# A change to a kernel

A Trainium2 kernel in raw Bass. Each change is traced through the code before it is run; then its result is given, and at the end why.

## The inputs

From the reference program:

~~~python
D_MODEL = 1024
BATCH = 1
SEQ = 512
DEPTH = 1
CHUNK = 64
EPS = 1e-6
NEG_INF = -1e30
CONV_CH = 512
CONV_K = 31
N_Q_HEADS = 8
N_KV_HEADS = 2
HEAD_DIM = 64
Q_GROUP = N_Q_HEADS // N_KV_HEADS
ATTN_WIDTH = N_Q_HEADS * HEAD_DIM
KV_WIDTH = N_KV_HEADS * HEAD_DIM
WINDOW = 128
WINDOW_CHUNKS = WINDOW // CHUNK
BAND = WINDOW_CHUNKS * CHUNK
N_BRANCH = 2
OFF_CONV = 0
OFF_Q = OFF_CONV + 2 * CONV_CH
OFF_K = OFF_Q + ATTN_WIDTH
OFF_V = OFF_K + KV_WIDTH
OFF_GATE = OFF_V + KV_WIDTH
IN_COLS = OFF_GATE + N_BRANCH * D_MODEL
PEER_HEADS = 8
PEER_NKEYS = 128
PEER_N = PEER_NKEYS * PEER_NKEYS
PEER_QDIM = 256
PEER_HALF = PEER_QDIM // 2
PEER_TOPK = 16
PEER_BLOCK = 128
N_MOD = 6
kernel_name = "hybrid_conv_swa_peer_block"
_drawn_inputs = setup_inputs
def setup_inputs(seed: int = 0) -> dict:
    key = jax.random.key(seed)
    ks = jax.random.split(key, 24)
    f32 = jnp.float32
    nrm = lambda k, shape, sc: jax.random.normal(k, shape, f32) * sc
    return {
        "x": nrm(ks[0], (BATCH, SEQ, D_MODEL), 1.0),
        "c": nrm(ks[1], (BATCH, D_MODEL), 1.0),
        "w_ada": nrm(ks[2], (DEPTH, D_MODEL, N_MOD * D_MODEL), D_MODEL ** -0.5),
        "b_ada": nrm(ks[3], (DEPTH, N_MOD * D_MODEL), 0.02),
        "g_norm1": 1.0 + nrm(ks[4], (DEPTH, D_MODEL), 0.02),
        "w_in": nrm(ks[5], (DEPTH, D_MODEL, IN_COLS), D_MODEL ** -0.5),
        "w_dw": nrm(ks[6], (DEPTH, CONV_K, CONV_CH), CONV_K ** -0.5),
        "b_dw": nrm(ks[7], (DEPTH, CONV_CH), 0.02),
        "ln_g": 1.0 + nrm(ks[8], (DEPTH, CONV_CH), 0.02),
        "ln_b": nrm(ks[9], (DEPTH, CONV_CH), 0.02),
        "w_conv_out": nrm(ks[10], (DEPTH, CONV_CH, D_MODEL), CONV_CH ** -0.5),
        "w_attn_out": nrm(ks[11], (DEPTH, ATTN_WIDTH, D_MODEL), ATTN_WIDTH ** -0.5),
        "attn_sinks": nrm(ks[12], (DEPTH, N_Q_HEADS), 0.5),
        "w_out": nrm(ks[13], (DEPTH, D_MODEL, D_MODEL), D_MODEL ** -0.5),
        "g_norm2": 1.0 + nrm(ks[14], (DEPTH, D_MODEL), 0.02),
        "w_pq": nrm(ks[15], (DEPTH, D_MODEL, PEER_HEADS * PEER_QDIM), D_MODEL ** -0.5),
        "sub_keys": nrm(ks[16], (DEPTH, PEER_HEADS, 2, PEER_NKEYS, PEER_HALF), PEER_HALF ** -0.5),
        "peer_u": nrm(ks[17], (DEPTH, PEER_N, D_MODEL), D_MODEL ** -0.5),
        "peer_v": nrm(ks[18], (DEPTH, PEER_N, D_MODEL), PEER_TOPK ** -0.5),
        "g_final": 1.0 + nrm(ks[19], (D_MODEL,), 0.02),
    }
def setup_inputs(seed=0):
    import zlib
    import numpy as np
    out = dict(_drawn_inputs(seed))
    spreads = {}
    factors = {'b_ada': 2.745,
     'g_norm1': 5.462,
     'b_dw': 6.081,
     'ln_g': 27.589,
     'ln_b': 27.118,
     'attn_sinks': 8.0,
     'g_norm2': 16.569,
     'g_final': 7.839}
    for name, (base, spread) in spreads.items():
        noise = np.random.default_rng([zlib.crc32(name.encode()), seed]).standard_normal(out[name].shape)
        drawn = base * np.exp(spread * noise) if base else spread * noise
        out[name] = jnp.asarray(drawn.astype(out[name].dtype))
    for name, factor in factors.items():
        out[name] = (out[name] * factor).astype(out[name].dtype)
    return out
~~~

## The kernel

This version passes the check below. Parts that the changes do not touch are left out, as marked.

~~~python
import math
import numpy as np
import concourse.bass as bass
from concourse import mybir
from contextlib import ExitStack
P = 128
D = 1024
T = 512
KT = D // P
TB = T // P
CT = 4
TAPS = 31
HEADS = 8
HD = 64
PAIRS = HEADS // 2
KEYS = 256
PH = 8
NK = 128
TOPK = 16
SLOTS = PH * TOPK
ROWBUF = 8
EPS = 1e-6
DB = TB - 1
DT = DB * P
XT = NK
HT = 32
PIECES = DT // HT
PRING = 3
EARLY = XT // 8
BODY = 16
LATE = BODY - BODY // 8
TURNS = XT // BODY
R_CONV, R_GATE, R_PROJ, R_WOUT, R_PQ, ROUNDS = 0, 1, 3, 4, 5, 7
MODS = 6
CAND = 65
N_RMS1 = 0
N_CONV = 1
N_QKV = N_CONV + 2 * CT
N_LN = N_QKV + 6
N_PROJ = N_LN + 2
N_WOUT = N_PROJ + 2 * KT
N_RMS2 = N_WOUT + KT
N_PQ = N_RMS2 + 1
N_TOK = N_PQ + 2 * PH
N_G2 = N_TOK + 2 * TB + 2
N_LIST = N_G2 + 2
BANKS = 4
def build(nc, stream, wada, wqkv, skT, xT, cols, rows, biasd, identd, puT, pu, pv, gmat, hsave, out):
    f32, f32r, i32, u32 = mybir.dt.float32, mybir.dt.float32r, mybir.dt.int32, mybir.dt.uint32
    ALU, ACT, AX = mybir.AluOpType, mybir.ActivationFunctionType, mybir.AxisListType
    NEG = -3.0e38
    with ExitStack() as ctx:
        def sb(name, shape, dt=f32):
            return ctx.enter_context(nc.sbuf_tensor(name, shape, dt))
        def sem(name):
            return ctx.enter_context(nc.semaphore(name))
        big = sb("big", [P, 4 * D * 4])
        wring = big[:, 0:8 * D].rearrange("p (s j k c) -> p s j k c", s=4, j=2, k=KT)
        hT = big[:, 8 * D:12 * D].rearrange("p (k t) -> p k t", k=KT)
        nT = big[:, 12 * D:16 * D].rearrange("p (k t) -> p k t", k=KT)
# ... lines 61 to 69 left out
        ones = sb("ones", [P, P])
        eps = sb("eps", [P, 1])
        cond = sb("cond", [P, KT])
        mod = sb("mod", [P, 6 * KT])
        coef = sb("coef", [P, 2, KT])
# ... lines 75 to 77 left out
        attnT = sb("attnT", [P, PAIRS, T])
# ... lines 79 to 102 left out
        gates = front.enter_context(nc.sbuf_tensor("gates", [P, 2 * KT, T], f32))
        PADT = T + TAPS - 1
        WORK = CT * PADT + CT * T + 2 * T + PAIRS * T + T
        W = front.enter_context(nc.sbuf_tensor("work", [P, WORK], f32))
# ... lines 107 to 113 left out
        o0 += PAIRS * T
        kT = W[:, o0:o0 + T]
        front.close()
        macc = gates[:, 0:2 * MODS, :].rearrange("p (q a) t -> p q (a t)", q=MODS)
        xs = sb("xs", [P, 2, KT, DT], f32r)
        As = sb("As", [P, 2, 2, DT], f32r)
        Us = sb("Us", [P, 2, 2, D], f32r)
        Vs = sb("Vs", [P, 2, 2, D], f32r)
        b_ada, g1, g2 = colv[:, 0:48], colv[:, 48:56], colv[:, 56:64]
# ... lines 123 to 126 left out
        Q = mid[:, :]
# ... lines 128 to 159 left out
        gel = att[:, 8 * DT:10 * DT].rearrange("p (s t) -> p s t", s=2)
        ps = ctx.enter_context(nc.psum_tensor("ps", [P, 8, 512], f32))
        PT_B, O_B = ps[:, 6, :], ps[:, 7, :]
        MOD = ps[:, 7, 0:6 * KT]
        small_here = sem("small_here")
        x_here = sem("x_here")
        qkvw_here = sem("qkvw_here")
        late_here = sem("late_here")
        out_done = [sem(f"out_done{e}") for e in range(2)]
        w_here = [sem(f"w_here{s}") for s in range(4)]
        pair_begun = sem("pair_begun")
        ada_here = [sem(f"ada_here{e}") for e in range(4)]
        ada_used, macc_ready = sem("ada_used"), sem("macc_ready")
        consts = sem("consts")
        cond_ready = sem("cond_ready")
        tile_done = sem("tile_done")
        bank_free = [sem(f"bank_free{b}") for b in range(BANKS)]
        mod_done = sem("mod_done")
        mod_ready = sem("mod_ready")
        sq_ready, sq_used = sem("sq_ready"), sem("sq_used")
        scaled = sem("scaled")
        n_ready = sem("n_ready")
        gate_done, gate_taken = sem("gate_done"), sem("gate_taken")
        gates_ready = sem("gates_ready")
        s_done, s_biased = sem("s_done"), sem("s_biased")
        nmx_ready, exp_done, p_ready = sem("nmx_ready"), sem("exp_done"), sem("p_ready")
        pt_done, pt_ready = sem("pt_done"), sem("pt_ready")
        o_done, o_ready = sem("o_done"), sem("o_ready")
        dve_step = sem("dve_step")
        dve_turn = sem("dve_turn")
        y_ready, yc_ready, yn_ready, silu_ready = sem("y_ready"), sem("yc_ready"), sem("yn_ready"), sem("silu_ready")
        merged = sem("merged")
        sc_done, sc_ready, sc_free = sem("sc_done"), sem("sc_ready"), sem("sc_free")
        pos_ready, sel_free = sem("pos_ready"), sem("sel_free")
        pool_step = sem("pool_step")
        sm_in, sm_exp = sem("sm_in"), sem("sm_exp")
# ... lines 196 to 210 left out
        y_sum, y_sq, y_std, y_out = sem("y_sum"), sem("y_sq"), sem("y_std"), sem("y_out")
        def freed(eng, n):
            eng.wait_ge(bank_free[n % BANKS], n // BANKS + 1)
        block = ctx.enter_context(nc.Block())
        @block.sync
        def _(sp):
            sp.dma_start(colv[:, :], cols).then_inc(small_here, 16)
            def load_round(r, wait):
                for s in range(4):
                    if wait:
                        sp.wait_ge(pair_begun, r * 4 + s - 2)
                    sp.dma_start(wring[:, s, :, :, :].rearrange("p a b c -> p (a b c)"),
                                 stream[bass.ds(r * 4 + s, 1), :, :].rearrange("a p f -> (a p) f")
                                 ).then_inc(w_here[s], 16)
            def load_ada(g, wait):
                for e in range(4):
                    if wait:
                        sp.wait_ge(ada_used, g * 4 + e - 3)
                    sp.dma_start(aring[:, e, :], wada[bass.ds(g * 4 + e, 1), :, :].rearrange("a p f -> (a p) f")
                                 ).then_inc(ada_here[e], 16)
# ... lines 231 to 248 left out
            def load_u(n, e):
                sp.dma_start(uraw[:, e, :], puT[bass.ds(n, 1), :, :].rearrange("a p f -> (a p) f")
                             ).then_inc(u_here[e], 16)
            for n in range(2):
                load_u(n, n)
            def piece_to_dram(r, k):
                sp.wait_ge(g_taken, r * 24 + 8 * (k + 1) + 4)
                sp.dma_start(gmat[bass.ds(r * PRING + k, 1), :, :].rearrange("a p f -> (a p) f"),
                             piece[:, k, :, :].rearrange("p i t -> p (i t)")).then_inc(piece_out[k], 16)
# ... lines 258 to 263 left out
            def load_v(g, e):
                sp.wait_ge(vlo_ready, g * BODY + 2 * e + 2)
                sp.dma_start(vraw[:, e % 2, :, :],
                             pv[bass.ds((g * BODY + 2 * e) * P, 2 * P), :].rearrange("(a p) f -> p a f", p=P)
                             ).then_inc(v_here[e % 2], 16)
            def load_g(g, q):
                sp.wait_ge(a_ready, g * BODY + 4 * q + 4)
                sp.dma_start(graw[:, q % 2, :, :, :].rearrange("p h a t -> p h (a t)"),
                             gmat[:, :, bass.ds((g * BODY + 4 * q) * HT, 4 * HT)].rearrange("h p f -> p h f")
                             ).then_inc(g_here[q % 2], 16)
            def load_turn(g, last=False):
                i = 0
                for e in range(BODY // 2):
                    if e % 2 == 0:
                        load_g(g, e // 2)
                    load_v(g, e)
                    for _ in range(1 if e % 4 == 3 else 2):
                        if not (last and i >= LATE - 2):
                            sp.wait_ge(ulo_ready, g * LATE + i + 1)
                            load_u(g * LATE + (EARLY + 2 + i), i % 2)
                        i += 1
# ... lines 285 to 298 left out
        def _(pool):
# ... lines 300 to 310 left out
            STEPS = 9
# ... lines 312 to 315 left out
                    def pstep(ins):
                        n[0] += 1
                        ins.then_inc(pool_step, 1)
                        pool.wait_ge(pool_step, h2 * (2 * STEPS) + n[0])
                        nc.gpsimd.sem_inc(pool_turn, 1)
# ... lines 321 to 334 left out
            def rest_early(n, e):
                pool.wait_ge(uhi_ready, n + 1)
                nc.gpsimd.sem_inc(pool_turn, 1)
                nc.gpsimd.tensor_tensor(Us[:, e, 1, :], uraw[:, e, :], Us[:, e, 0, :].bitcast(f32), ALU.subtract
                                        ).then_inc(ulo_early, 1)
# ... lines 340 to 343 left out
            def fetch(table, k0, r0, wait):
                for s in range(ROWBUF):
                    if wait:
                        pool.wait_ge(row_used, k0 + (r0 - ROWBUF + s + 1))
                    nc.gpsimd.tensor_copy(islot[:, s:s + 1], eidx[:, bass.ds(k0 + s, 1)]).then_inc(slot_copied, 1)
                    pool.wait_ge(slot_copied, k0 + (r0 + s + 1))
                    nc.gpsimd.sem_inc(pool_turn, 1)
                    nc.gpsimd.indirect_dma_start(
                        out=row[:, s, :], out_offset=None, in_=table,
                        in_offset=bass.IndirectOffsetOnAxis(ap=islot[:, s:s + 1], axis=0)).then_inc(row_here[s], 16)
# ... lines 354 to 362 left out
        def _(pe):
            def bank(n):
                if n >= BANKS:
                    pe.wait_ge(bank_free[n % BANKS], n // BANKS)
                return ps[:, n % BANKS, :]
            def column_sums(n, sq0, count):
                o = bank(n)
                for k in range(count):
                    pe.wait_ge(sq_ready, sq0 + k + 1)
                    mm = nc.tensor.matmul(o, ones[:, :], sq[:, (sq0 + k) % 2, :], start=(k == 0), stop=(k == count - 1))
                    mm.then_inc(sq_used if k < count - 1 else tile_done, 1)
            def modulation(q):
                pe.wait_ge(macc_ready, q + 1)
                for c in range(KT):
                    mm = nc.tensor.matmul(MOD[:, q * KT + c:q * KT + c + 1], macc[:, q, c * P:(c + 1) * P], ones[:, 0:1],
                                          start=True, stop=True)
                return mm
            def product(o, lhs, rhs, count=KT, begins=False):
                for k in range(count):
                    mm = nc.tensor.matmul(o, lhs(k), rhs(k), start=(k == 0), stop=(k == count - 1))
                    if begins and k == 0:
                        mm.then_inc(pair_begun, 1)
                return mm
            pe.wait_ge(consts, 1)
            column_sums(N_RMS1, 0, KT)
            modulation(0)
            modulation(1).then_inc(mod_done, 1)
            pe.wait_ge(n_ready, KT)
            for s in range(4):
                pe.wait_ge(w_here[s], (R_CONV + 1) * 16)
                for j in range(2):
                    mm = product(bank(N_CONV + 2 * s + j), lambda k: wring[:, s, j, k, :], lambda k: nT[:, k, :], begins=j == 0)
                    mm.then_inc(tile_done, 1)
            pe.wait_ge(qkvw_here, 16)
            for j in range(5):
                mm = product(bank(N_QKV + j), lambda k: qkvw[:, j, k, :], lambda k: nT[:, k, :])
                mm.then_inc(tile_done, 1)
            o = bank(N_QKV + 5)
            for b in range(TB):
                mm = product(o[:, b * P:(b + 1) * P], lambda k: nT[:, k, b * P:(b + 1) * P], lambda k: qkvw[:, 5, k, :])
            mm.then_inc(tile_done, 1)
            pe.wait_ge(mod_ready, 1)
            for q in range(2, MODS - 1):
                modulation(q)
            modulation(MODS - 1).then_inc(mod_done, 1)
            pe.wait_ge(mod_ready, 3)
            for j in range(2, 6):
                freed(pe, N_QKV + j)
            pe.wait_ge(late_here, 64)
            def att_scores(a):
                b, m = divmod(a, PAIRS)
                if a >= 2:
                    pe.wait_ge(s_biased, a - 1)
                k0, c0 = (0, P) if b == 0 else ((b - 1) * P, 0)
                for e in range(2):
                    mm = nc.tensor.matmul(ps[:, 2 * (a % 2) + e, c0:KEYS], qT[e * HD:(e + 1) * HD, m, b * P:(b + 1) * P],
                                          kT[e * HD:(e + 1) * HD, k0:(b + 1) * P], start=True, stop=True)
                mm.then_inc(s_done, 1)
            def gate_tile(a):
                s, j = a % 8 // 2, a % 2
                if j == 0:
                    pe.wait_ge(w_here[s], (a // 8 + R_GATE + 1) * 16)
                if a >= 2:
                    pe.wait_ge(gate_taken, a - 1)
                mm = product(ps[:, 4 + a % 2, :], lambda k: wring[:, s, j, k, :], lambda k: nT[:, k, :], begins=j == 0)
                mm.then_inc(gate_done, 1)
            def att_out(a):
                b, m = divmod(a, PAIRS)
                tiles = (1,) if b == 0 else (0, 1)
                pe.wait_ge(p_ready, a + 1)
                if a >= 1:
                    pe.wait_ge(pt_ready, a)
                for e in range(2):
                    for c in tiles:
                        mm = nc.tensor.transpose(PT_B[:, (2 * e + c) * P:(2 * e + c + 1) * P],
                                                 pexp[:, a % 2, e, c * P:(c + 1) * P], ident[:, :])
                mm.then_inc(pt_done, 1)
                if a + 2 < TB * PAIRS:
                    att_scores(a + 2)
                if a + 1 < TB * PAIRS:
                    gate_tile(a + 1)
                pe.wait_ge(pt_ready, a + 1)
                if m == 0 and b >= 1:
                    pe.wait_ge(o_ready, b)
                for e in range(2):
                    for c in tiles:
                        mm = nc.tensor.matmul(O_B[e * HD:(e + 1) * HD, m * P:(m + 1) * P],
                                              vtok[:, b - 1 + c, e * HD:(e + 1) * HD], ptsb[:, a % 2, 2 * e + c, :],
                                              start=(c == tiles[0]), stop=(c == 1))
                if m == PAIRS - 1:
                    mm.then_inc(o_done, 1)
# ... lines 454 to 456 left out
            for a in range(TB * PAIRS):
                att_out(a)
            pe.wait_ge(s_biased, TB * PAIRS)
            o = bank(N_LN)
            pe.wait_ge(y_ready, CT)
            mm = product(o, lambda k: ones[:, :], lambda k: y[:, k, :], CT)
            mm.then_inc(tile_done, 1)
            column_sums(N_LN + 1, KT, CT)
            pe.wait_ge(silu_ready, CT)
            for s in range(4):
                pe.wait_ge(w_here[s], (R_PROJ + 1) * 16)
                for j in range(2):
                    n = N_PROJ + 4 * s + 2 * j
                    mm = product(bank(n), lambda k: wring[:, s, j, k, :], lambda k: y[:, k, :], CT, begins=j == 0)
                    mm.then_inc(tile_done, 1)
                    mm = product(bank(n + 1), lambda k: wring[:, s, j, CT + k, :], lambda k: attnT[:, k, :], CT)
                    mm.then_inc(tile_done, 1)
            pe.wait_ge(merged, KT)
            for s in range(4):
                pe.wait_ge(w_here[s], (R_WOUT + 1) * 16)
                for j in range(2):
                    mm = product(bank(N_WOUT + 2 * s + j), lambda k: wring[:, s, j, k, :], lambda k: gates[:, k, :],
                                 begins=j == 0)
                    mm.then_inc(tile_done, 1)
            column_sums(N_RMS2, KT + CT, KT)
            pe.wait_ge(n_ready, 2 * KT)
            with pe.Fori(0, 2) as r:
                for s in range(4):
                    pe.wait_ge(w_here[s], (r + R_PQ + 1) * 16)
                    for j in range(2):
                        n0 = N_PQ + 2 * s + j
                        pe.wait_ge(bank_free[n0 % BANKS], r * 2 + n0 // BANKS)
                        mm = product(ps[:, n0 % BANKS, :], lambda k: wring[:, s, j, k, :], lambda k: nT[:, k, :], begins=j == 0)
                        mm.then_inc(tile_done, 1)
                    pe.wait_ge(bank_free[(N_PQ + 2 * s) % BANKS], r * 2 + (N_PQ + 2 * s) // BANKS + 1)
                    pe.wait_ge(bank_free[(N_PQ + 2 * s + 1) % BANKS], r * 2 + (N_PQ + 2 * s + 1) // BANKS + 1)
                    pe.wait_ge(sc_ready, r * 4 + s + 1)
                    for b in range(TB):
# ... lines 495 to 501 left out
            for w in range(2 * TB + 2):
# ... lines 503 to 505 left out
                for q in range(4):
                    mm = nc.tensor.transpose(o[:, q * P:(q + 1) * P], src[:, 4 * half + q, b * P:(b + 1) * P],
                                             ident[:, :])
                mm.then_inc(tile_done, 1)
            pe.wait_ge(mod_ready, 4)
            for half in range(2):
                o = bank(N_G2 + half)
                for q in range(4):
                    mm = nc.tensor.matmul(o[:, q * P:(q + 1) * P], ones[:, :], diag[:, 4 * half + q, :],
                                          start=True, stop=True)
                mm.then_inc(tile_done, 1)
            pe.wait_ge(list_in, 1)
            for q, src in enumerate((isel, jsel, gw)):
# ... lines 519 to 526 left out
            def hidden(n, e, early=False):
                if early:
                    pe.wait_ge(ulo_early, n + 1)
                else:
                    pe.wait_ge(ulo_ready, n - (EARLY - 1))
                pe.wait_ge(gel_ready, n + 1)
                for k in range(KT):
                    hi, lo = (Us[:, e, w, k * P:(k + 1) * P] for w in range(2))
                    for a, b in ((hi, 0), (hi, 1), (lo, 0)):
                        mm = nc.tensor.matmul(ps[:, 6 + e, 0:DT], a, xs[:, b, k, :],
                                              start=(k == 0 and a is hi and b == 0), stop=(k == KT - 1 and a is lo))
                mm.then_inc(u_done, 1)
# ... lines 539 to 550 left out
            def output(o, e, last=False):
                pe.wait_ge(alo_ready, o + (1 + 3))
                pe.wait_ge(vlo_ready, o + (1 + 4))
                for b in range(DB):
                    hi, lo = (As[:, e, w, b * P:(b + 1) * P] for w in range(2))
                    for a, w in ((hi, 0), (hi, 1), (lo, 0)):
                        for half in range(2):
                            mm = nc.tensor.matmul(ps[:, 2 * b + half, :], a, Vs[:, e, w, half * T:(half + 1) * T],
                                                  start=False, stop=(last and a is lo))
                mm.then_inc(v_done, 1)
            def dense_turn(g, last=False):
                for d in range(BODY):
                    nxt = d + 1
                    if nxt % 8 != 7 and not (last and nxt == BODY):
                        i = nxt - nxt // 8
                        hidden(g * LATE + (EARLY + i), i % 2)
                    output(g * BODY + d, d % 2, last and d == BODY - 1)
# ... lines 568 to 576 left out
        def _(act):
# ... lines 578 to 580 left out
            def squares(src, n0, used, count, need):
                for k in range(count):
                    need(k)
                    if k >= 2:
                        act.wait_ge(sq_used, used + k - 1)
                    f(sq[:, (n0 + k) % 2, :], src(k), ACT.Square).then_inc(sq_ready, 1)
            def root(n, count):
                act.wait_ge(tile_done, n + 1)
                f(std, ps[:, n % BANKS, :], ACT.Sqrt, bias=eps[:, 0:1], scale=1.0 / count
                  ).then_inc(bank_free[n % BANKS], 1)
            def modulate(stage, shift0):
                for k in range(KT):
                    act.wait_ge(scaled, stage * KT + k + 1)
                    f(nT[:, k, :], nT[:, k, :], ACT.Identity, scale=coef[:, stage, k:k + 1],
                      bias=mod[:, shift0 + k:shift0 + k + 1]).then_inc(n_ready, 1)
# ... lines 596 to 598 left out
            root(N_RMS1, D)
            act.wait_ge(mod_ready, 1)
            modulate(0, 0)
            for m in range(CT):
                n = N_CONV + 2 * m + 1
                act.wait_ge(tile_done, n + 1)
                if m >= 2:
                    freed(act, n - 5)
                f(sg[:, m % 2, :], ps[:, n % BANKS, :], ACT.Sigmoid).then_inc(bank_free[n % BANKS], 1)
            for j in range(6):
                n = N_QKV + j
                act.wait_ge(tile_done, n + 1)
                dst = (qT[:, j, :] if j < 4 else kT[:, :] if j == 4 else
                       vtok[:, :, :].rearrange("p b d -> p (b d)"))
                f(dst, ps[:, n % BANKS, :], ACT.Copy, scale=HD ** -0.5 if j < 4 else 1.0
                  ).then_inc(bank_free[n % BANKS], 1)
            def att_evac(a):
                b = a // PAIRS
                act.wait_ge(pt_done, a + 1)
                s0 = P if b == 0 else 0
                view = lambda t: t.rearrange("p (e k) -> p e k", e=2)[:, :, s0:KEYS]
                f(view(ptsb[:, a % 2, :, :].rearrange("p c q -> p (c q)")), view(PT_B), ACT.Copy).then_inc(pt_ready, 1)
                if a % PAIRS == PAIRS - 1:
                    act.wait_ge(o_done, b + 1)
                    f(attnT[:, :, b * P:(b + 1) * P], O_B.rearrange("p (m q) -> p m q", m=PAIRS), ACT.Copy
                      ).then_inc(o_ready, 1)
            for a in range(TB * PAIRS):
                c0 = P if a < PAIRS else 0
                act.wait_ge(gate_done, a + 1)
                f(gates[:, a, :], ps[:, 4 + a % 2, :], ACT.Copy).then_inc(gate_taken, 1)
                act.wait_ge(nmx_ready, a + 1)
                if a >= 2:
                    act.wait_ge(pt_done, a - 1)
# ... lines 632 to 634 left out
                f(es[:, a % 2, :], mx[:, a % 2, :], ACT.Exp).then_inc(exp_done, 1)
                if a >= 1:
                    att_evac(a - 1)
            att_evac(TB * PAIRS - 1)
            act.wait_ge(gate_taken, TB * PAIRS)
            for j in range(4):
                f(gates[:, 4 * j:4 * j + 4, :], gates[:, 4 * j:4 * j + 4, :], ACT.Sigmoid).then_inc(gates_ready, 1)
            squares(lambda k: y[:, k, :], KT, KT - 1, CT, lambda k: act.wait_ge(yc_ready, k + 1))
            root(N_LN + 1, CT * P)
            for m in range(CT):
                act.wait_ge(yn_ready, m + 1)
                f(y[:, m, :], y[:, m, :], ACT.Silu, scale=ln_g[:, m:m + 1], bias=ln_b[:, m:m + 1]).then_inc(silu_ready, 1)
            squares(lambda k: hT[:, k, :], KT + CT, KT + CT - 2, KT, lambda k: freed(act, N_WOUT + k))
            root(N_RMS2, D)
            act.wait_ge(mod_ready, 3)
            modulate(1, 3 * KT)
            for k in range(KT):
                act.wait_ge(n_ready, KT + k + 1)
                f(xs[:, 0, k, :], nT[:, k, P:T], ACT.Copy).then_inc(xhi_ready, 1)
            nc.scalar.sem_inc(sc_ready, 1)
            nc.scalar.sem_inc(sc_free, 2)
            with act.Fori(0, PH // 2) as h2:
                h = h2 * 2
                for e in range(2):
                    for half in range(2):
                        n0 = N_PQ + 2 * e + half
                        act.wait_ge(tile_done, h * 2 + n0 + 1)
                        f(qh[:, e, half, :], ps[:, n0 % BANKS, :], ACT.Copy).then_inc(bank_free[n0 % BANKS], 1)
                    act.wait_ge(sc_done, h + e + 1)
                    act.wait_ge(sc_free, h + e + 1)
# ... lines 665 to 669 left out
            for w in range(2 * TB + 2):
                n = N_TOK + w
                act.wait_ge(tile_done, n + 1)
                dst, q = (h_out, w) if w < 2 * TB else (n_tok, w - 2 * TB)
                f(dst[:, q * T:(q + 1) * T], ps[:, n % BANKS, :], ACT.Copy).then_inc(bank_free[n % BANKS], 1)
            for half in range(2):
                n = N_G2 + half
# ... lines 677 to 682 left out
            def round_u(n, e, g):
                act.wait_ge(u_here[e], g * 16 + 16)
                act.wait_ge(u_done, n + 1)
                f(Us[:, e, 0, :], uraw[:, e, :], ACT.Copy).then_inc(uhi_ready, 1)
# ... lines 687 to 715 left out
            def dense_turn(g, last=False):
                for d in range(BODY):
# ... lines 718 to 729 left out
                    act.wait_ge(v_done, o + 1)
                    f(Vs[:, d % 2, 0, :], vraw[:, d // 2 % 2, d % 2, :], ACT.Copy).then_inc(vhi_ready, 1)
            with act.Fori(0, TURNS // 2) as g:
                dense_turn(g)
# ... lines 734 to 744 left out
        def _(dve):
            v = nc.vector
            count = [0]
            def step(ins):
                count[0] += 1
                ins.then_inc(dve_step, 1)
            def settled():
                dve.wait_ge(dve_step, count[0])
            def scale_rows(stage):
                n = N_RMS2 if stage else N_RMS1
                freed(dve, n)
                step(v.reciprocal(rstd, std))
                settled()
                for k in range(KT):
                    if stage and k == 0:
                        dve.wait_ge(gate_done, 2 * KT)
                    v.tensor_tensor(nT[:, k, :], hT[:, k, :], rstd, ALU.mult).then_inc(scaled, 1)
            def take_mod(done, c0, c1):
                dve.wait_ge(mod_done, done)
                return v.tensor_tensor(mod[:, c0:c1], MOD[:, c0:c1], b_ada[:, c0:c1], ALU.add)
            dve.wait_ge(cond_ready, 1)
            def modulation(q):
                for k in range(KT):
                    dve.wait_ge(ada_here[k % 4], 16 * (2 * q + k // 4 + 1))
                    if k == 0:
                        i = v.tensor_scalar(macc[:, q, :], aring[:, k % 4, :], cond[:, k:k + 1], None, ALU.mult)
                    else:
                        dve.wait_ge(ada_used, q * KT + k)
                        i = v.scalar_tensor_tensor(macc[:, q, :], aring[:, k % 4, :], cond[:, k:k + 1],
                                                   macc[:, q, :], ALU.mult, ALU.add)
                    if k < KT - 1:
                        i.then_inc(ada_used, 1)
                    else:
                        i.then_inc(macc_ready, 1)
                        dve.wait_ge(macc_ready, q + 1)
                        v.sem_inc(ada_used, 1)
            modulation(0)
            dve.wait_ge(x_here, 16)
            scale_rows(0)
            modulation(1)
            step(take_mod(1, 0, 2 * KT))
            settled()
            v.scalar_tensor_tensor(coef[:, 0, :], mod[:, KT:2 * KT], 1.0, g1, ALU.add, ALU.mult).then_inc(mod_ready, 1)
            dve.wait_ge(consts, 4)
            for m in range(CT):
                modulation(m + 2)
                n = N_CONV + 2 * m
                dve.wait_ge(tile_done, n + 1)
                freed(dve, n + 1)
                v.tensor_tensor(u[:, m, TAPS - 1:PADT], ps[:, n % BANKS, :], sg[:, m % 2, :], ALU.mult
                                ).then_inc(bank_free[n % BANKS], 1)
            take_mod(2, 2 * KT, 6 * KT).then_inc(mod_ready, 1)
            dve.wait_ge(mod_ready, 2)
            v.scalar_tensor_tensor(coef[:, 1, :], mod[:, 4 * KT:5 * KT], 1.0, g2, ALU.add, ALU.mult
                                   ).then_inc(mod_ready, 1)
            dve.wait_ge(late_here, 64)
            step(v.tensor_scalar(nsink[:, :], rowv[:, 0:HEADS], -1.0, None, ALU.mult))
            settled()
            def att_norm(a):
                c0 = P if a < PAIRS else 0
                dve.wait_ge(exp_done, a + 1)
                step(v.tensor_tensor(den[:, a % 2, :], rs[:, a % 2, :], es[:, a % 2, :], ALU.add))
                settled()
                step(v.reciprocal(rden[:, a % 2, :], den[:, a % 2, :]))
                settled()
                for e in range(2):
                    i = v.tensor_scalar(pexp[:, a % 2, e, c0:KEYS], pexp[:, a % 2, e, c0:KEYS],
                                        rden[:, a % 2, e:e + 1], None, ALU.mult)
                i.then_inc(p_ready, 1)
            tap_end = [0] * CT
            def conv_tap(k):
                for m in range(CT):
                    if k == 0:
                        i = v.tensor_scalar(y[:, m, :], u[:, m, 0:T], w_dw[:, m, 0:1], b_dw[:, m:m + 1],
                                            ALU.mult, ALU.add)
                    else:
                        dve.wait_ge(dve_step, tap_end[m])
                        i = v.scalar_tensor_tensor(y[:, m, :], u[:, m, k:k + T], w_dw[:, m, k:k + 1], y[:, m, :],
                                                   ALU.mult, ALU.add)
                    if k < TAPS - 1:
                        step(i)
                        tap_end[m] = count[0]
                    else:
                        i.then_inc(y_ready, 1)
            for a in range(TB * PAIRS):
                m = a % PAIRS
                c0 = P if a < PAIRS else 0
                S = ps[:, 2 * (a % 2):2 * (a % 2) + 2, :]
# ... lines 833 to 835 left out
                v.tensor_tensor(ssb[:, a % 2, :, c0:KEYS], S[:, :, c0:KEYS], bias[:, 2 * m:2 * m + 2, c0:KEYS],
                                ALU.add).then_inc(s_biased, 1)
                dve.wait_ge(s_biased, a + 1)
                step(v.tensor_reduce(mx[:, a % 2, :], ssb[:, a % 2, :, c0:KEYS], axis=AX.X, op=ALU.max))
# ... lines 840 to 844 left out
                                ).then_inc(nmx_ready, 1)
                if a >= 1:
                    att_norm(a - 1)
                for k in range(2 * a, min(2 * a + 2, TAPS)):
                    conv_tap(k)
            att_norm(TB * PAIRS - 1)
            dve.wait_ge(y_ready, CT)
            dve.wait_ge(tile_done, N_LN + 1)
            v.tensor_scalar(rstd, ps[:, N_LN % BANKS, :], 1.0 / (CT * P), None, ALU.mult
                            ).then_inc(bank_free[N_LN % BANKS], 1)
            freed(dve, N_LN)
            for m in range(CT):
# ... lines 857 to 859 left out
            settled()
            dve.wait_ge(yc_ready, CT)
            for m in range(CT):
                v.tensor_tensor(y[:, m, :], y[:, m, :], rstd, ALU.mult).then_inc(yn_ready, 1)
            for d in range(KT):
                n = N_PROJ + 2 * d
                if d == 0:
                    dve.wait_ge(gates_ready, 4)
                dve.wait_ge(tile_done, n + 2)
                v.tensor_tensor(gates[:, d, :], ps[:, n % BANKS, :], gates[:, d, :], ALU.mult
                                ).then_inc(bank_free[n % BANKS], 1)
                v.tensor_tensor(gates[:, KT + d, :], ps[:, (n + 1) % BANKS, :], gates[:, KT + d, :], ALU.mult
                                ).then_inc(bank_free[(n + 1) % BANKS], 1)
                freed(dve, n)
                freed(dve, n + 1)
                v.tensor_tensor(gates[:, d, :], gates[:, d, :], gates[:, KT + d, :], ALU.add).then_inc(merged, 1)
            dve.wait_ge(mod_ready, 2)
            for d in range(KT):
                n = N_WOUT + d
                dve.wait_ge(tile_done, n + 1)
                v.scalar_tensor_tensor(hT[:, d, :], ps[:, n % BANKS, :], mod[:, 2 * KT + d:2 * KT + d + 1], hT[:, d, :],
                                       ALU.mult, ALU.add).then_inc(bank_free[n % BANKS], 1)
            for k in range(4, KT):
                freed(dve, N_WOUT + k)
# ... lines 884 to 887 left out
            def hstep(ins, h):
                per[0] += 1
                ins.then_inc(dve_step, 1)
            def hsettled(h, e, k):
                dve.wait_ge(dve_step, h * k + base + per[0])
                v.sem_inc(dve_turn, 1)
            STEPS = 72
# ... lines 895 to 996 left out
            def rest_u(n, e):
                dve.wait_ge(uhi_ready, n + 1)
                v.tensor_tensor(Us[:, e, 1, :], uraw[:, e, :], Us[:, e, 0, :].bitcast(f32), ALU.subtract
                                ).then_inc(ulo_ready, 1)
# ... lines 1001 to 1021 left out
            def dot(g, s):
                dve.wait_ge(row_here[s], (g + 1) * 16)
                v.tensor_tensor_reduce(out=row[:, s, :], in0=row[:, s, :], in1=n_tok, scale=1.0, scalar=0.0,
                                       op0=ALU.mult, op1=ALU.add, accum_out=dot1[:, s:s + 1]).then_inc(row_used, 1)
            def dots_out(g):
                dve.wait_ge(row_used, g * ROWBUF + ROWBUF)
                v.tensor_copy(dots[:, bass.ds(g * ROWBUF, ROWBUF)], dot1[:, :]).then_inc(dots_ready, 1)
                dve.wait_ge(dots_ready, g + 1)
            def add_row(g, s):
                dve.wait_ge(row_here[s], (g + 1) * 16)
                dve.wait_ge(row_used, g * ROWBUF + (s - 1))
                v.scalar_tensor_tensor(acc[:, s % 2, :], row[:, s, :],
                                       act_w[:, bass.ds(g * ROWBUF + (s - SLOTS), 1)],
                                       acc[:, s % 2, :], ALU.mult, ALU.add).then_inc(row_used, 1)
            def dense_turn(g, rows, last=False):
                for d in range(BODY):
                    nxt = d + 1
                    if nxt % 8 != 7 and not (last and nxt == BODY):
                        i = nxt - nxt // 8
                        rest_u(g * LATE + (EARLY + i), i % 2)
                    weigh(g, d)
                    for s in (2 * (d % 4), 2 * (d % 4) + 1):
                        rows(g * 4 + d // 4, s)
                    if rows is dot and d % 4 == 3:
                        dots_out(g * 4 + d // 4)
# ... lines 1047 to 1074 left out
def slope_bias():
    slopes = (2.0 ** (-8.0 * np.arange(1, HEADS + 1) / HEADS)).astype(np.float32)
    q = np.arange(P)[:, None] + P
    k = np.arange(KEYS)[None, :]
    chunk = k // HD - q // HD
    seen = (chunk == 0) | (chunk == -1)
    dist = np.abs(q - k).astype(np.float32)
    order = [m + PAIRS * e for m in range(PAIRS) for e in range(2)]
    return np.stack([np.where(seen, -slopes[h] * dist, np.float32(-1e30)) for h in order], 1).astype(np.float32)
def tiles(w):
    n = w.shape[1] // P
    return w.reshape(-1, P, n, P).transpose(2, 1, 0, 3).reshape(n, P, -1)
def kernel(x, c, w_ada, b_ada, g_norm1, w_in, w_dw, b_dw, ln_g, ln_b, w_conv_out, w_attn_out, attn_sinks, w_out,
# ... lines 1088 to 1091 left out
    A = np.asarray
# ... lines 1093 to 1117 left out
    aps = [nc.dram_tensor(k, a.shape, _mybir.dt.from_np(a.dtype), kind="ExternalInput").ap() for k, a in arrays.items()]
    out = nc.dram_tensor("out", (T, D), _mybir.dt.float32, kind="ExternalOutput").ap()
    gmat = nc.dram_tensor("gmat", (PIECES, P, NK * HT), _mybir.dt.float32, kind="Internal").ap()
    hsave = nc.dram_tensor("hsave", (P, TB * D), _mybir.dt.float32, kind="Internal").ap()
# ... lines 1122 to 1125 left out
~~~

## The check

Each version is built for the chip and then run in the instruction-level simulator with its race detector on. The run must end, and the outputs must be finite and agree with the reference within bounds. A version can fail by a data race, a semaphore race, a deadlock, NaN or inf, wrong values, a read of memory that it has not written, or a refusal by the build. The simulator fills memory that was never written with NaN and refuses most reads of bytes that still belong to an earlier tile.

## Change 1, to the kernel above

~~~diff
--- before.py
+++ after.py
@@ -10,6 +10,7 @@
 TB = T // P
 CT = 4
 TAPS = 31
+TAPS_BEFORE = 15
 HEADS = 8
 HD = 64
 PAIRS = HEADS // 2
@@ -38,7 +39,7 @@
 N_QKV = N_CONV + 2 * CT
 N_LN = N_QKV + 6
 N_PROJ = N_LN + 2
-N_WOUT = N_PROJ + 2 * KT
+N_WOUT = N_PROJ + 2 * KT - 4
 N_RMS2 = N_WOUT + KT
 N_PQ = N_RMS2 + 1
 N_TOK = N_PQ + 2 * PH
@@ -160,7 +161,8 @@
         gel = att[:, 8 * DT:10 * DT].rearrange("p (s t) -> p s t", s=2)
         ps = ctx.enter_context(nc.psum_tensor("ps", [P, 8, 512], f32))
         PT_B, O_B = ps[:, 6, :], ps[:, 7, :]
-        MOD = ps[:, 7, 0:6 * KT]
+        MOD = ps[:, 7, 0:MODS * KT]
+        MOD2 = ps[:, 3, KEYS:KEYS + MODS * KT]
         small_here = sem("small_here")
         x_here = sem("x_here")
         qkvw_here = sem("qkvw_here")
@@ -189,6 +191,7 @@
         dve_turn = sem("dve_turn")
         y_ready, yc_ready, yn_ready, silu_ready = sem("y_ready"), sem("yc_ready"), sem("yn_ready"), sem("silu_ready")
         merged = sem("merged")
+        attn_projected, attn_merged = sem("attn_projected"), sem("attn_merged")
         sc_done, sc_ready, sc_free = sem("sc_done"), sem("sc_ready"), sem("sc_free")
         pos_ready, sel_free = sem("pos_ready"), sem("sel_free")
         pool_step = sem("pool_step")
@@ -374,11 +377,13 @@
             def modulation(q):
                 pe.wait_ge(macc_ready, q + 1)
                 for c in range(KT):
-                    mm = nc.tensor.matmul(MOD[:, q * KT + c:q * KT + c + 1], macc[:, q, c * P:(c + 1) * P], ones[:, 0:1],
+                    mm = nc.tensor.matmul((MOD if q < 2 else MOD2)[:, q * KT + c:q * KT + c + 1], macc[:, q, c * P:(c + 1) * P], ones[:, 0:1],
                                           start=True, stop=True)
                 return mm
-            def product(o, lhs, rhs, count=KT, begins=False):
+            def product(o, lhs, rhs, count=KT, begins=False, need=None):
                 for k in range(count):
+                    if need is not None:
+                        pe.wait_ge(n_ready, need + k + 1)
                     mm = nc.tensor.matmul(o, lhs(k), rhs(k), start=(k == 0), stop=(k == count - 1))
                     if begins and k == 0:
                         mm.then_inc(pair_begun, 1)
@@ -387,11 +392,11 @@
             column_sums(N_RMS1, 0, KT)
             modulation(0)
             modulation(1).then_inc(mod_done, 1)
-            pe.wait_ge(n_ready, KT)
             for s in range(4):
                 pe.wait_ge(w_here[s], (R_CONV + 1) * 16)
                 for j in range(2):
-                    mm = product(bank(N_CONV + 2 * s + j), lambda k: wring[:, s, j, k, :], lambda k: nT[:, k, :], begins=j == 0)
+                    mm = product(bank(N_CONV + 2 * s + j), lambda k: wring[:, s, j, k, :], lambda k: nT[:, k, :], begins=j == 0,
+                                 need=0 if s == 0 and j == 0 else None)
                     mm.then_inc(tile_done, 1)
             pe.wait_ge(qkvw_here, 16)
             for j in range(5):
@@ -402,10 +407,6 @@
                 mm = product(o[:, b * P:(b + 1) * P], lambda k: nT[:, k, b * P:(b + 1) * P], lambda k: qkvw[:, 5, k, :])
             mm.then_inc(tile_done, 1)
             pe.wait_ge(mod_ready, 1)
-            for q in range(2, MODS - 1):
-                modulation(q)
-            modulation(MODS - 1).then_inc(mod_done, 1)
-            pe.wait_ge(mod_ready, 3)
             for j in range(2, 6):
                 freed(pe, N_QKV + j)
             pe.wait_ge(late_here, 64)
@@ -441,6 +442,10 @@
                     att_scores(a + 2)
                 if a + 1 < TB * PAIRS:
                     gate_tile(a + 1)
+                if 8 <= a < 8 + MODS - 2:
+                    mm = modulation(a - 6)
+                    if a == 7 + MODS - 2:
+                        mm.then_inc(mod_done, 1)
                 pe.wait_ge(pt_ready, a + 1)
                 if m == 0 and b >= 1:
                     pe.wait_ge(o_ready, b)
@@ -457,20 +462,35 @@
             for a in range(TB * PAIRS):
                 att_out(a)
             pe.wait_ge(s_biased, TB * PAIRS)
+            pe.wait_ge(mod_ready, 2)
             o = bank(N_LN)
             pe.wait_ge(y_ready, CT)
             mm = product(o, lambda k: ones[:, :], lambda k: y[:, k, :], CT)
             mm.then_inc(tile_done, 1)
+            def attn_projection(d):
+                if d == 0:
+                    pe.wait_ge(gate_taken, 2 * KT)
+                    pe.wait_ge(o_ready, TB)
+                if d % 2 == 0:
+                    pe.wait_ge(w_here[d // 2], (R_PROJ + 1) * 16)
+                mm = product(ps[:, 4 + d, :], lambda k: wring[:, d // 2, d % 2, CT + k, :], lambda k: attnT[:, k, :], CT)
+                mm.then_inc(attn_projected, 1)
+            attn_projection(0)
             column_sums(N_LN + 1, KT, CT)
+            for d in range(1, 4):
+                attn_projection(d)
             pe.wait_ge(silu_ready, CT)
             for s in range(4):
-                pe.wait_ge(w_here[s], (R_PROJ + 1) * 16)
+                if s >= 2:
+                    pe.wait_ge(w_here[s], (R_PROJ + 1) * 16)
                 for j in range(2):
-                    n = N_PROJ + 4 * s + 2 * j
+                    d = 2 * s + j
+                    n = N_PROJ + (d if d < 4 else 2 * d - 4)
                     mm = product(bank(n), lambda k: wring[:, s, j, k, :], lambda k: y[:, k, :], CT, begins=j == 0)
                     mm.then_inc(tile_done, 1)
-                    mm = product(bank(n + 1), lambda k: wring[:, s, j, CT + k, :], lambda k: attnT[:, k, :], CT)
-                    mm.then_inc(tile_done, 1)
+                    if d >= 4:
+                        mm = product(bank(n + 1), lambda k: wring[:, s, j, CT + k, :], lambda k: attnT[:, k, :], CT)
+                        mm.then_inc(tile_done, 1)
             pe.wait_ge(merged, KT)
             for s in range(4):
                 pe.wait_ge(w_here[s], (R_WOUT + 1) * 16)
@@ -479,14 +499,14 @@
                                  begins=j == 0)
                     mm.then_inc(tile_done, 1)
             column_sums(N_RMS2, KT + CT, KT)
-            pe.wait_ge(n_ready, 2 * KT)
-            with pe.Fori(0, 2) as r:
+            for r in range(2):
                 for s in range(4):
                     pe.wait_ge(w_here[s], (r + R_PQ + 1) * 16)
                     for j in range(2):
                         n0 = N_PQ + 2 * s + j
                         pe.wait_ge(bank_free[n0 % BANKS], r * 2 + n0 // BANKS)
-                        mm = product(ps[:, n0 % BANKS, :], lambda k: wring[:, s, j, k, :], lambda k: nT[:, k, :], begins=j == 0)
+                        mm = product(ps[:, n0 % BANKS, :], lambda k: wring[:, s, j, k, :], lambda k: nT[:, k, :],
+                                     begins=j == 0, need=KT if r == s == j == 0 else None)
                         mm.then_inc(tile_done, 1)
                     pe.wait_ge(bank_free[(N_PQ + 2 * s) % BANKS], r * 2 + (N_PQ + 2 * s) // BANKS + 1)
                     pe.wait_ge(bank_free[(N_PQ + 2 * s + 1) % BANKS], r * 2 + (N_PQ + 2 * s + 1) // BANKS + 1)
@@ -636,14 +656,14 @@
                 if a >= 1:
                     att_evac(a - 1)
             att_evac(TB * PAIRS - 1)
-            act.wait_ge(gate_taken, TB * PAIRS)
-            for j in range(4):
-                f(gates[:, 4 * j:4 * j + 4, :], gates[:, 4 * j:4 * j + 4, :], ACT.Sigmoid).then_inc(gates_ready, 1)
             squares(lambda k: y[:, k, :], KT, KT - 1, CT, lambda k: act.wait_ge(yc_ready, k + 1))
             root(N_LN + 1, CT * P)
             for m in range(CT):
                 act.wait_ge(yn_ready, m + 1)
                 f(y[:, m, :], y[:, m, :], ACT.Silu, scale=ln_g[:, m:m + 1], bias=ln_b[:, m:m + 1]).then_inc(silu_ready, 1)
+            act.wait_ge(gate_taken, TB * PAIRS)
+            for j in (0, 2, 1, 3):
+                f(gates[:, 4 * j:4 * j + 4, :], gates[:, 4 * j:4 * j + 4, :], ACT.Sigmoid).then_inc(gates_ready, 1)
             squares(lambda k: hT[:, k, :], KT + CT, KT + CT - 2, KT, lambda k: freed(act, N_WOUT + k))
             root(N_RMS2, D)
             act.wait_ge(mod_ready, 3)
@@ -750,7 +770,7 @@
                 ins.then_inc(dve_step, 1)
             def settled():
                 dve.wait_ge(dve_step, count[0])
-            def scale_rows(stage):
+            def scale_rows(stage, between=None):
                 n = N_RMS2 if stage else N_RMS1
                 freed(dve, n)
                 step(v.reciprocal(rstd, std))
@@ -759,9 +779,11 @@
                     if stage and k == 0:
                         dve.wait_ge(gate_done, 2 * KT)
                     v.tensor_tensor(nT[:, k, :], hT[:, k, :], rstd, ALU.mult).then_inc(scaled, 1)
+                    if between and k == 3:
+                        between()
             def take_mod(done, c0, c1):
                 dve.wait_ge(mod_done, done)
-                return v.tensor_tensor(mod[:, c0:c1], MOD[:, c0:c1], b_ada[:, c0:c1], ALU.add)
+                return v.tensor_tensor(mod[:, c0:c1], (MOD if done == 1 else MOD2)[:, c0:c1], b_ada[:, c0:c1], ALU.add)
             dve.wait_ge(cond_ready, 1)
             def modulation(q):
                 for k in range(KT):
@@ -778,13 +800,15 @@
                         i.then_inc(macc_ready, 1)
                         dve.wait_ge(macc_ready, q + 1)
                         v.sem_inc(ada_used, 1)
+            def first_coefficients():
+                step(take_mod(1, 0, 2 * KT))
+                settled()
+                v.scalar_tensor_tensor(coef[:, 0, :], mod[:, KT:2 * KT], 1.0, g1, ALU.add, ALU.mult
+                                       ).then_inc(mod_ready, 1)
             modulation(0)
+            modulation(1)
             dve.wait_ge(x_here, 16)
-            scale_rows(0)
-            modulation(1)
-            step(take_mod(1, 0, 2 * KT))
-            settled()
-            v.scalar_tensor_tensor(coef[:, 0, :], mod[:, KT:2 * KT], 1.0, g1, ALU.add, ALU.mult).then_inc(mod_ready, 1)
+            scale_rows(0, first_coefficients)
             dve.wait_ge(consts, 4)
             for m in range(CT):
                 modulation(m + 2)
@@ -793,10 +817,6 @@
                 freed(dve, n + 1)
                 v.tensor_tensor(u[:, m, TAPS - 1:PADT], ps[:, n % BANKS, :], sg[:, m % 2, :], ALU.mult
                                 ).then_inc(bank_free[n % BANKS], 1)
-            take_mod(2, 2 * KT, 6 * KT).then_inc(mod_ready, 1)
-            dve.wait_ge(mod_ready, 2)
-            v.scalar_tensor_tensor(coef[:, 1, :], mod[:, 4 * KT:5 * KT], 1.0, g2, ALU.add, ALU.mult
-                                   ).then_inc(mod_ready, 1)
             dve.wait_ge(late_here, 64)
             step(v.tensor_scalar(nsink[:, :], rowv[:, 0:HEADS], -1.0, None, ALU.mult))
             settled()
@@ -826,6 +846,8 @@
                         tap_end[m] = count[0]
                     else:
                         i.then_inc(y_ready, 1)
+            for k in range(TAPS_BEFORE):
+                conv_tap(k)
             for a in range(TB * PAIRS):
                 m = a % PAIRS
                 c0 = P if a < PAIRS else 0
@@ -845,8 +867,13 @@
                                 ).then_inc(nmx_ready, 1)
                 if a >= 1:
                     att_norm(a - 1)
-                for k in range(2 * a, min(2 * a + 2, TAPS)):
-                    conv_tap(k)
+                if a < TAPS - TAPS_BEFORE:
+                    conv_tap(TAPS_BEFORE + a)
+                if a == 14:
+                    take_mod(2, 2 * KT, 6 * KT).then_inc(mod_ready, 1)
+                    dve.wait_ge(mod_ready, 2)
+                    v.scalar_tensor_tensor(coef[:, 1, :], mod[:, 4 * KT:5 * KT], 1.0, g2, ALU.add, ALU.mult
+                                           ).then_inc(mod_ready, 1)
             att_norm(TB * PAIRS - 1)
             dve.wait_ge(y_ready, CT)
             dve.wait_ge(tile_done, N_LN + 1)
@@ -862,16 +889,23 @@
             for m in range(CT):
                 v.tensor_tensor(y[:, m, :], y[:, m, :], rstd, ALU.mult).then_inc(yn_ready, 1)
             for d in range(KT):
-                n = N_PROJ + 2 * d
-                if d == 0:
-                    dve.wait_ge(gates_ready, 4)
-                dve.wait_ge(tile_done, n + 2)
+                n = N_PROJ + (d if d < 4 else 2 * d - 4)
+                if d % 4 == 0:
+                    dve.wait_ge(gates_ready, 2 * (d // 4) + 2)
+                if d < 4:
+                    dve.wait_ge(attn_projected, d + 1)
+                dve.wait_ge(tile_done, n + (1 if d < 4 else 2))
                 v.tensor_tensor(gates[:, d, :], ps[:, n % BANKS, :], gates[:, d, :], ALU.mult
                                 ).then_inc(bank_free[n % BANKS], 1)
-                v.tensor_tensor(gates[:, KT + d, :], ps[:, (n + 1) % BANKS, :], gates[:, KT + d, :], ALU.mult
-                                ).then_inc(bank_free[(n + 1) % BANKS], 1)
+                if d < 4:
+                    v.tensor_tensor(gates[:, KT + d, :], ps[:, 4 + d, :], gates[:, KT + d, :], ALU.mult
+                                    ).then_inc(attn_merged, 1)
+                    dve.wait_ge(attn_merged, d + 1)
+                else:
+                    v.tensor_tensor(gates[:, KT + d, :], ps[:, (n + 1) % BANKS, :], gates[:, KT + d, :], ALU.mult
+                                    ).then_inc(bank_free[(n + 1) % BANKS], 1)
+                    freed(dve, n + 1)
                 freed(dve, n)
-                freed(dve, n + 1)
                 v.tensor_tensor(gates[:, d, :], gates[:, d, :], gates[:, KT + d, :], ALU.add).then_inc(merged, 1)
             dve.wait_ge(mod_ready, 2)
             for d in range(KT):
~~~

### Trace

1. Hunks in order.
- Constants: `TAPS_BEFORE = 15`; `N_WOUT` drops by 4.
- PSUM: `MOD` stays in bank 7 (0:48); new `MOD2 = ps[:, 3, KEYS:KEYS + MODS * KT]`, bank 3, columns 256:304.
- Semaphores `attn_projected`, `attn_merged` added.
- PE: `modulation` picks MOD or MOD2; `product` gets `need`; the `n_ready` wait goes per k. The block of modulations 2..5 and its `mod_ready` 3 wait leave; they return in `att_out(8)`..`att_out(11)`. `attn_projection(0..3)` uses banks 4..7; the PROJ loop is renumbered; the Fori over r becomes a Python loop.
- ACT: the sigmoids move behind Silu, order 0, 2, 1, 3.
- DVE: `scale_rows(0, first_coefficients)`, `modulation(1)` earlier, fifteen taps before attention, `take_mod(2, ...)` at a == 14, merge loop reworked.

2. Tile numbering. N_QKV = 9, N_LN = 15, N_PROJ = 17. d = 0..3 use 17..20; d = 4 uses 21, 22; d = 7 uses 27, 28; N_WOUT = 29. N_RMS2 = 37, N_PQ = 38 against 42 before, both bank 2 modulo 4. One fewer use per bank agrees with the `//BANKS` thresholds. Each of 17..28 gets one `tile_done` and one `bank_free`. DVE waits `n + 1` for d < 4 and `n + 2` above, which matches. Closed.

3. Could the DVE start deadlock? `modulation(0)`, `modulation(1)` need only `ada_here` and `cond_ready`. `scale_rows(0)` needs `freed(N_RMS1)`, given by ACT's root after `column_sums`, which waits on neither modulation. After k == 3, `take_mod(1, ...)` waits `mod_done` 1, from PE's `modulation(1)` with `macc_ready` 2, already given. ACT's `modulate(0, 0)` waits `mod_ready` 1, which follows. `scaled` reaches 8 and `n_ready` 8. No cycle. The per-k waits 1..8 sit in the first product only, and later products follow it on PE. The PQ form waits 9..16. Closed.

4. Taps: 0..14 before the loop, then `TAPS_BEFORE + a` for a = 0..15 gives 15..30. Each after tap 0 waits its own `tap_end[m]`, and `y_ready` reaches 4 at tap 30. The last `u` write precedes the nsink step, whose `settled()` waits for a later DVE completion. What else lies in y's bytes is in lines left out.

5. Wait counts at the end of attention. `take_mod(2, ...)` at a == 14 waits `mod_done` 2, raised in `att_out(11)`. That needs `p_ready` 12, from `att_norm(11)` in DVE iteration 12. Iteration 14 is later, so no cycle. `mod_ready` goes to 2, then 3; PE's wait for 2 before bank(15), which is bank 3, protects MOD2. Closed.

6. Projections. `attn_projection(0)` waits `gate_taken` 16 and `o_ready` 4; PE has already waited `pt_ready` 16. Banks 4, 5, 6, 7 are then free and attnT is complete. Weights come under `w_here[0]` and `w_here[1]` at the PROJ count; slots 0 and 1 are overwritten only after `pair_begun` from later PE products. DVE waits `attn_projected` d + 1. `gates_ready` 2 covers j = 0 and 2, slots 0..3 and 8..11, exactly what d = 0..3 read; 4 covers the rest. Closed.

7. MOD2 shares bank 3 with the scores of odd a. Can PE write it while DVE reads? In `att_out(8)`, `p_ready` 9 comes from DVE iteration 9, after `dve.wait_ge(s_biased, a + 1)` with a = 9; the bank-3 read is finished. In `att_out(9)`, `att_scores(11)` raises `s_done` 12, then `gate_tile(10)` waits `gate_taken` 9, then `modulation(3)` writes bank 3. DVE iteration 11 may read bank 3, columns 0:256, at that time; no PE wait before `modulation(3)` asks for `s_biased` 12. The same holds for `modulation(5)` against iteration 13, and for `take_mod` at a = 14 against `att_scores(15)` in `att_out(13)`.

8. The bytes are disjoint, but the Trainium skill's PSUM page says two engines in one bank and quadrant collide even at disjoint columns if they overlap in time. Between `att_scores(11)` and `modulation(3)` stand eight full 512-column products, while DVE has one conv tap (four 512-element operations) and then its read. An overlap looks unlikely by time, yet nothing orders it. This stays a possible fault.

9. Do the later start flags damage MOD2? `att_scores(13)` and `(15)` use start=True in bank 3, clearing bits over the bank; the skill's PSUM page says only bits are cleared, not data. Each modulation column is one closed matmul. The MOD2 data survive until a == 14.

10. Now the source operand of the moved matmuls. `macc = gates[:, 0:2 * MODS, :].rearrange("p (q a) t -> p q (a t)", q=MODS)` makes macc[:, q] the bytes of gates slots 2q and 2q + 1. So q = 2 is slots 4, 5; q = 3 is 6, 7; q = 4 is 8, 9; q = 5 is 10, 11. Who else writes them? ACT, in the attention loop: `f(gates[:, a, :], ps[:, 4 + a % 2, :], ACT.Copy).then_inc(gate_taken, 1)`.

11. Before the change, modulations 2..5 and PE's `mod_ready` 3 wait preceded all of attention, so macc was dead by then. After it, run by hand: `att_out(8)` waits `p_ready` 9, which follows `exp_done` 9 in ACT iteration 8. Gate copies 0..8 have been issued before that Exp on ACT's FIFO; PE's `gate_tile(9)` also waits `gate_taken` 8, so copies 0..7 are complete. `modulation(2)` then reads slots 4 and 5, holding gate pre-activations instead of the conditioning sums. `att_out(9)` reads 6, 7; `att_out(10)` reads 8, 9; `att_out(11)` reads 10, 11, with copy 11 issued before the Exp behind `p_ready` 12. Every one is overwritten.

12. Is there instead a race on these bytes? The DVE writes of macc 2..5 precede the DVE release of conv bank 3 (tile 7), needed for PE's tile 11, ahead of the gate tiles. The ACT copies precede the PE reads by `gate_taken` and by the `p_ready` chain. `pe.wait_ge(macc_ready, q + 1)` was met long ago and guards nothing here. The accesses are ordered, in the wrong order: the bytes are initialised and finite.

13. Consequence: MOD2 columns 16:48 become sums of gate pre-activations over 128 partitions. `take_mod(2, 2 * KT, 6 * KT)` puts them into the residual gate `mod[:, 2 * KT + d]`, the second shift, `coef[:, 1, :]` and the last gate. hT, the second norm's output and PEER routing all change far beyond rounding. Nothing in this path makes an inf or NaN.

14. The Python loop for r passes integers to the same waits; lines 495 to 501 are left out and dense_turn is partly left out, and neither touches macc. Ranking: the overwritten macc is certain on every schedule; the bank-3 overlap of steps 7 and 8 is possible only, though a detector that demands order per bank would report it first. The forecast is a run that ends with finite but wrong outputs.

Verdict before the run: it gives wrong values (chance of passing: 3 in 100).

### Result

The version failed with a data race.

~~~text
PsumBankConflict: PSUM bank conflict (core 0): DVE READ(ps) and the earlier PE WRITE(ps) both use PSUM bank 3, partitions 0-31, and nothing orders them: the earlier instruction is PE instruction #341 and engine DVE is only synchronized with PE instructions through #332.
Prior Instruction I-1547 :  PE Matmult wait:S[macc_ready]>=4 out=[dt.float32@ps_set+1816:[[4096, 128], [1, 1]]] in=[dt.float32@ones_set:[[128, 128], [1, 1]], dt.float32@gates_set+3072:[[8192, 128], [1, 128]]] start_tensor_calc=True stop_tensor_calc=True tile_size=(128, 128) tile_position=(0, 0) 
Current Instruction I-5822 : DVE TensorTensor wait:S[exp_done]>=10 out=[dt.float32@att_set+512:[[4096, 128], [1, 512]]] in=[dt.float32@ps_set+1024:[[4096, 128], [512, 2], [1, 256]], dt.float32@low_set+3584:[[4096, 128], [1, 512]]] op=AluOpType.add  update:S[s_biased]++1
~~~

## Trying a fix

Step 7 found this: out=ps_set+1816 and gates_set+3072 identify modulation(3)'s first column in bank 3, and exp_done>=10 likely marks iteration 11's read there. The same step's take_mod overlap and the slots 4 to 11 overwritten in steps 10 and 11 need mending too.

~~~diff
--- before.py
+++ after.py
@@ -443,7 +443,7 @@
                 if a + 1 < TB * PAIRS:
                     gate_tile(a + 1)
-                if 8 <= a < 8 + MODS - 2:
-                    mm = modulation(a - 6)
-                    if a == 7 + MODS - 2:
+                if a % 2 == 0 and a < 2 * (MODS - 2):
+                    mm = modulation(a // 2 + 2)
+                    if a == 2 * (MODS - 3):
                         mm.then_inc(mod_done, 1)
                 pe.wait_ge(pt_ready, a + 1)
@@ -870,5 +870,5 @@
                 if a < TAPS - TAPS_BEFORE:
                     conv_tap(TAPS_BEFORE + a)
-                if a == 14:
+                if a == 15:
                     take_mod(2, 2 * KT, 6 * KT).then_inc(mod_ready, 1)
                     dve.wait_ge(mod_ready, 2)
~~~

At even a, p_ready a + 1 follows the odd score read, and the next odd scores come later on PE. Modulations 2..5 at 0, 2, 4, 6 precede the gate tiles for slots 4, 6, 8, 10. At iteration 15 no bank-3 scores remain, and mod_ready 2 holds the next tile. mod_done 2 comes from att_out(6), so no cycle forms. The remaining risk is the reworked projections and early taps against left-out lines, never reached by a passing run. Chance of passing: 85 in 100.

The patched version passed the check.

The pass confirms that the race is gone and the outputs agree; the patched version was not run on a chip. The patch cures the fault by placement, with no new wait. It gives up modulations at `att_out(8)` to `att_out(11)`, which now stand at 0, 2, 4 and 6, and `take_mod` at iteration 14. No run tested either hunk alone. That the read is iteration 11's rests on left-out lines.

## Why change 1 failed

One rule decides the reported failure. Accesses by two engines to one PSUM bank and quadrant have to be kept apart, whatever the columns, as the Trainium skill's PSUM page states. In `att_out(9)` PE issues `modulation(3)` into bank 3 after `att_scores(11)`, and no semaphore orders its writes against the DVE's read of those scores.

A second rule decides the fault that the run did not reach. `macc` borrows slots of `gates`, so each modulation has to read its two slots before the gate copies fill them.

Before the change modulations 2 to 5 stood ahead of attention and wrote bank 7, so they shared no bank with the scores. PE's program order put their reads of `macc` before the gate tiles of those slots. `pe.wait_ge(mod_ready, 3)` kept attention's writes to bank 7 behind the DVE's read of `MOD`.

A chip is exposed too: the skill page says overlapping accesses raise `PSUM_COLLISION` and spoil data even at disjoint columns. Whether they overlap in time was not run.

The trace in hindsight. Step 14 went wrong. It called the bank-3 overlap "possible only" and ranked the overwritten `macc` first, though step 7 had the exact pair and had shown that no PE wait before `modulation(3)` asks for `s_biased` 12. A missing order is there on every schedule, and the detector stops at it before outputs are compared. Step 14 even says that such a detector "would report it first", then forecasts otherwise.

Step 8's "unlikely by time" was also unsupported: it worked out no time for PE's fp32 products or for the DVE's tap operations. The verdict does not turn on it, because the detector asks for an order.

Steps 10 to 13 hold on the printed lines as a second fault, which the failing run stopped too early to show. The patched version lacks it: `modulation(q)` is issued in `att_out(2q - 4)`, while the gate tile for slot 2q comes only in `att_out(2q - 1)`.

To carry over. When matmuls are moved to a PSUM bank that another engine reads or writes, check for an order against every such access in the same 32-partition quadrants, by bank rather than by columns. Once a pair has none, rank the race ahead of any wrong value, whatever the timing suggests.
